# A change to a kernel

A Trainium2 kernel in Tile. Each change is traced through the code before it is run; then its result is given, and at the end why.

## The inputs

From the reference program:

~~~python
D_MODEL = 1024
BATCH = 1
SEQ = 512
DEPTH = 2
N_META = 16
CHUNK = 64
SUB = 16
RET_HEADS = 4
RET_DK = 128
RET_DV = 128
GLA_HEADS = 4
GLA_DK = 64
GLA_DV = 128
GLA_GATE_RANK = 16
GLA_TAU = 16.0
D_FF = 2816
CONV_W = 3
ROPE_BASE = 10000.0
EPS = 1e-6
RET_QK = RET_HEADS * RET_DK
RET_V = RET_HEADS * RET_DV
GLA_QK = GLA_HEADS * GLA_DK
GLA_V = GLA_HEADS * GLA_DV
D_MIX = RET_V + GLA_V
IN_SPLITS = (RET_QK, RET_QK, RET_V, RET_V, GLA_QK, GLA_QK, GLA_V, GLA_V, GLA_GATE_RANK)
IN_WIDTH = 2 * RET_QK + 2 * RET_V + 2 * GLA_QK + 2 * GLA_V + GLA_GATE_RANK
kernel_name = "hybrid_retention_gla_convffn"
_drawn_inputs = setup_inputs
def setup_inputs(seed: int = 0) -> dict:
    key = jax.random.key(seed)
    ks = jax.random.split(key, 18)
    nrm = lambda k, shape, s: jax.random.normal(k, shape, jnp.float32) * s
    gain = lambda k, shape: 1.0 + 0.02 * jax.random.normal(k, shape, jnp.float32)
    return {
        "x": nrm(ks[0], (BATCH, SEQ, D_MODEL), 1.0),
        "meta_tokens": nrm(ks[1], (N_META, D_MODEL), 1.0),
        "pre_mix_norm": gain(ks[2], (DEPTH, D_MODEL)),
        "w_in": nrm(ks[3], (DEPTH, D_MODEL, IN_WIDTH), D_MODEL ** -0.5),
        "gla_gate_w2": nrm(ks[4], (DEPTH, GLA_GATE_RANK, GLA_QK), GLA_GATE_RANK ** -0.5),
        "gla_gate_b": nrm(ks[5], (DEPTH, GLA_QK), 0.1),
        "ret_norm_w": gain(ks[6], (DEPTH, RET_V)),
        "gla_norm_w": gain(ks[7], (DEPTH, GLA_V)),
        "w_out": nrm(ks[8], (DEPTH, D_MIX, D_MODEL), D_MIX ** -0.5),
        "post_mix_norm": gain(ks[9], (DEPTH, D_MODEL)),
        "pre_ffn_norm": gain(ks[10], (DEPTH, D_MODEL)),
        "ffn_up": nrm(ks[11], (DEPTH, D_MODEL, 2 * D_FF), D_MODEL ** -0.5),
        "ffn_conv_w": nrm(ks[12], (DEPTH, CONV_W, 2 * D_FF), CONV_W ** -0.5),
        "ffn_conv_b": nrm(ks[13], (DEPTH, 2 * D_FF), 0.02),
        "ffn_down": nrm(ks[14], (DEPTH, D_FF, D_MODEL), D_FF ** -0.5),
        "post_ffn_norm": gain(ks[15], (DEPTH, D_MODEL)),
    }
def setup_inputs(seed=0):
    import zlib
    import numpy as np
    out = dict(_drawn_inputs(seed))
    spreads = {}
    factors = {'ret_norm_w': 2.885, 'gla_norm_w': 3.08, 'post_ffn_norm': 2.822}
    for name, (base, spread) in spreads.items():
        noise = np.random.default_rng([zlib.crc32(name.encode()), seed]).standard_normal(out[name].shape)
        drawn = base * np.exp(spread * noise) if base else spread * noise
        out[name] = __import__('jax').numpy.asarray(drawn.astype(out[name].dtype))
    for name, factor in factors.items():
        out[name] = (out[name] * factor).astype(out[name].dtype)
    return out
~~~

## The kernel

This version passes the check below. Parts that the changes do not touch are left out, as marked.

~~~python
import math
from contextlib import ExitStack
import concourse.bass as bass
import concourse.tile as tile
from concourse import mybir
from concourse._compat import with_exitstack
F16 = mybir.dt.float16
F32 = mybir.dt.float32
U8 = mybir.dt.uint8
AF = mybir.ActivationFunctionType
ALU = mybir.AluOpType
P = 128
NMETA = 16
SEQ = 512
L = NMETA + SEQ
D = 1024
KD = D // P
DEPTH = 2
INW = 3600
DFF = 2816
KF = DFF // P
NH = 4
# ... lines 23 to 25 left out
CHUNKS = [(0, 128), (128, 128), (256, 128), (384, 128), (512, 16)]
HALF = 256
SPLIT = 232
WN = max(272, L - SPLIT)
LEVELS = [1, 2, 4, 8, 16, 32, 64]
SX = 8.0
SW = 128.0
SA = 8.0
# ... lines 34 to 45 stand in the diff
C_RQ, C_RK, C_RV, C_RG, C_GQ, C_GK, C_GV, C_GR, C_GA = 0, 512, 1024, 1536, 2048, 2304, 2560, 3072, 3584
R_PRE, R_POST, R_PREF, R_POSTF, R_RET, R_GLA, R_GB = 0, 16, 32, 48, 64, 72, 80
NROW = 84
TILES = [("ga", 0)] + [(nm, h) for nm, n in (("gk", 2), ("gq", 2), ("gv", 4)) for h in range(n)]
# ... lines 50 to 61 stand in the diff
    t = pool.tile([shape[0], -(-n * size // CELL) * CELL // size], dt, tag=tag, name=name, **({"bufs": bufs} if bufs else {}))[:, :n]
    names = "abcdef"[: len(shape) - 1]
    return t if len(names) == 1 else t.rearrange(f"p ({' '.join(names)}) -> p {' '.join(names)}", **dict(zip(names, shape[1:])))
class Block:
    def __init__(self, kern, layer, src, nk, c0, w):
        self.kern, self.src, self.nk, self.c0, self.w = kern, src, nk, c0, w
        self.unit = self.st = None
# ... lines 69 to 75 stand in the diff
    def fetch(self):
        if self.unit is not None:
            return
        nc = self.kern.nc
        if self.st is None:
# ... lines 81 to 90 stand in the diff
            for j in range(1, self.unit.shape[2]):
                nc.gpsimd.tensor_copy(out=self.unit[:, :, j], in_=self.unit[:, :, 0])
class Quarter:
    FROM = {"w11": (0, 0), "t1": (0, 1), "t2": (1, 1), "w22": (1, 1), "t3": (0, 1), "w21": (1, 0), "t4": (1, 0)}
    def __init__(self, kern, src, what, kk, nk, acc):
        self.kern, self.src, self.what, self.kk, self.nk, self.acc = kern, src, what, kk, nk, acc
        self.unit = None
        self.ahead = QAHEAD
    def load(self, st=None):
        if st is None:
            st = cell(self.kern.stage, [P, 2, 512], F32, *self.kern.stage_of(DEPTH))
        st = st[:, : self.nk]
        a, b = self.FROM[self.what]
        r0 = (a * HK + self.kk) * P
        load = self.kern.nc.sync.dma_start(st, self.src[r0 : r0 + self.nk * P, 512 * b : 512 * b + 512].rearrange("(k p) c -> p k c", p=P))
        self.kern.tc.keep_in_program_order(load)
        return st
    def fetch(self):
        if self.unit is not None:
            return
        kern, nc, kk = self.kern, self.kern.nc, self.kk
        add = lambda to, x: nc.vector.tensor_tensor(out=to, in0=to, in1=x, op=ALU.add)
        if self.what == "w11":
            x = self.acc["w11", kk] = self.load(kern.w11_place(kk))
        elif self.what == "w22":
            x = self.acc["w22", kk] = self.load()
        elif self.what == "w21":
            x = self.load()
# ... lines 119 to 125 stand in the diff
        nc.vector.scalar_tensor_tensor(out=self.unit[:, 1], in0=x, scalar=SW, in1=self.unit[:, 0], op0=ALU.mult, op1=ALU.subtract)
class Kern:
    def __init__(self, ctx, tc, a):
        self.tc, self.nc, self.a = tc, tc.nc, a
        nc = self.nc
# ... lines 131 to 137 stand in the diff
        self.pmm = pool("pmm", 3, space=bass.MemoryType.PSUM)
# ... lines 139 to 144 stand in the diff
        for _ in range(n):
            i = 0
            while i < len(self.bg):
                try:
                    if next(self.bg[i]) is None:
# ... lines 150 to 153 left out
    def finish(self, gen):
        if gen in self.bg:
            self.bg.remove(gen)
        for _ in gen:
            pass
    def drain(self):
        while self.bg:
            self.tick(TICK)
# ... lines 162 to 168 stand in the diff
        return "stage%d" % layer, "st", STAGES[layer]
# ... lines 170 to 189 stand in the diff
            at += n
# ... lines 191 to 196 stand in the diff
    def first_gains(self, r0):
        nc = self.nc
        pt = self.mx([P, 16], "ptc")
        nc.tensor.transpose(pt, r0[:16, :], self.ident[:16, :16])
        nc.vector.tensor_copy(self.par[:, 0:16], pt)
        nc.vector.tensor_scalar(out=self.pars[:, 0:16], in0=pt, scalar1=SX, scalar2=None, op0=ALU.mult)
    def gains(self):
        nc, a = self.nc, self.a
        rows = [self.g([P, P], F32, "rows") for i in range(5)]
        for nm, off in (("post_mix_norm", R_POST), ("pre_ffn_norm", R_PREF), ("post_ffn_norm", R_POSTF),
                        ("ret_norm_w", R_RET), ("gla_norm_w", R_GLA), ("gla_gate_b", R_GB)):
            n = 2 * a[nm].shape[1] // P
            nc.sync.dma_start(rows[0][off - 16 : off - 16 + n, :], a[nm].rearrange("l (t p) -> (l t) p", p=P))
# ... lines 210 to 215 left out
        n = NROW - 16
        nc.tensor.transpose(pt[:, :n], rows[0][:n, :], self.ident[:n, :n])
        for i in range(4):
            nc.tensor.transpose(pt[:, 96 + 88 * i : 96 + 88 * (i + 1)], rows[1 + i][:88, :], self.ident[:88, :88])
        nc.vector.tensor_copy(self.par[:, 16:], pt[:, :n])
        nc.vector.tensor_scalar(out=self.pars[:, 16:], in0=pt[:, :32], scalar1=SX, scalar2=None, op0=ALU.mult)
        nc.vector.tensor_copy(self.cvec, pt[:, 96 : 96 + 352])
        yield
    def mixer_constants(self):
        nc, a, c = self.nc, self.a, self.const
        mf = self.g([P, len(LEVELS), 64], F32, "maskf")
# ... lines 227 to 241 stand in the diff
        t = self.sm([P, 10], "rs_t")
        r = self.sm([P, 10], "rs_r")
        if not isinstance(eps, float):
            nc.vector.tensor_tensor(out=t[:w, :n], in0=ss, in1=eps, op=ALU.add)
        else:
            nc.vector.tensor_scalar(out=t[:w, :n], in0=ss, scalar1=scale, scalar2=eps, op0=ALU.mult, op1=ALU.add)
        nc.gpsimd.tensor_tensor(out=r[:w, :n], in0=t[:w, :n], in1=self.mhalf[:w, :n], op=ALU.pow)
        return r
    def split(self, dst, src, n0, n1):
        self.nc.scalar.activation(dst[:, 0, n0:n1], src, AF.Copy)
        self.nc.vector.tensor_tensor(out=dst[:, 1, n0:n1], in0=src, in1=dst[:, 0, n0:n1], op=ALU.subtract)
    def token_rstd(self, acc, n0, n1, out):
        nc = self.nc
        n = n1 - n0
        nk = -(-n // P)
        w = -(-n // nk)
        at = [min(i * w, n - w) for i in range(nk)]
        st = self.mx([P, 8], "nst")
        for i, c0 in enumerate(at):
            nc.tensor.matmul(st[:w, i : i + 1], acc[:, c0 : c0 + w], self.ones[:, :1], start=True, stop=True)
        r = self.rstd(st[:w, :nk], nk, 1.0 / D, EPS, w)
        yield
        bc = self.mx([P, WN], "nbc")
        for i, c0 in enumerate(at):
            self.spread(bc[:, c0 : c0 + w], r[:w, i : i + 1], w)
        out.append(bc)
    def sumsq(self, acc, k, src, n, last):
        nc = self.nc
        if k == 0:
            nc.scalar.activation(acc[:, :n], src, AF.Square)
        else:
            sq = self.sm([P, WN], "sq", bufs=3)
            nc.scalar.activation(sq[:, :n], src, AF.Square)
            eng = nc.vector if last else nc.gpsimd
            eng.tensor_tensor(out=acc[:, :n], in0=acc[:, :n], in1=sq[:, :n], op=ALU.add)
    def norms(self, m, acc, xh, n0, n1, rpost, rpre):
        nc = self.nc
        n = n1 - n0
        yield
        out = []
        yield from self.token_rstd(acc, n0, n1, out)
        bc = out[0]
# ... lines 284 to 290 stand in the diff
            if k in (3, 6):
                yield
        yield
        yield from self.token_rstd(acc2, n0, n1, out)
        yield from self.scaled(out[1], xh, n0, n1, rpre)
    def product(self, ps, units, rhs, n0, n1):
# ... lines 297 to 299 left out
        for i, ((w, kk), x) in enumerate(zip(units, rhs)):
            nc.tensor.matmul(ps[:, :n], w[:, 0, kk, :], x[:, 0, n0:n1], start=i == 0, stop=False)
            nc.tensor.matmul(ps[:, :n], w[:, 0, kk, :], x[:, 1, n0:n1], start=False, stop=False)
            nc.tensor.matmul(ps[:, :n], w[:, 1, kk, :], x[:, 0, n0:n1], start=False, stop=i == tot - 1)
            if i % 8 == 7 and i + 1 < tot:
                self.tick(self.rate)
    def load_x(self):
        nc, a = self.nc, self.a
        self.xh = self.next_xh()
        nc.vector.memset(self.ss, 1.0)
        self.xs = []
        for t, (c0, w) in enumerate(CHUNKS):
            xt = [self.g([P, 512], F32, "xt") for _ in range(2)]
            for i in range(2):
# ... lines 314 to 317 left out
                else:
                    nc.sync.dma_start(xt[i][:w, :], a["x"][0, c0 - NMETA : c0 - NMETA + w, sl])
            self.xs.append(xt)
# ... lines 321 to 328 left out
    def start(self):
        nc = self.nc
        rows = self.load_x()
        nc.scalar.activation(self.first, self.mhalf, AF.Square)
        wu = self.mx([P, P], "warm")
        for _ in range(WARM):
# ... lines 335 to 349 left out
    def squares(self, t, y):
        nc = self.nc
        w = CHUNKS[t][1]
        for i in range(2):
            x, acc = self.xs[t][i][:w], self.ss[:w, 2 * t + i : 2 * t + i + 1]
# ... lines 355 to 362 left out
    def first_part(self, k, ys, t0, t1, n0, n1):
# ... lines 364 to 366 left out
        for t in range(t0, t1):
            c0, w = CHUNKS[t]
# ... lines 369 to 373 left out
    def first_xh(self, t0, t1, n0, n1):
# ... lines 375 to 382 left out
        for t, r in zip(range(t0, t1), rs):
            c0, w = CHUNKS[t]
# ... lines 385 to 401 left out
    def raw_h(self, t0, t1, n0, n1):
        nc = self.nc
        for k in range(KD):
            pt = self.mx([P, WN], "pth")
            for t in range(t0, t1):
                c0, w = CHUNKS[t]
# ... lines 408 to 411 left out
    def plan(self):
        a = self.a
        self.blocks, self.key = [], {}
# ... lines 415 to 418 left out
        for l in range(DEPTH):
            for nm, h in TILES:
                add((l, nm, h), a["w_in"][l], KD, *((C_GA, 16) if nm == "ga" else (cols[nm] + P * h, P)))
            for i in range(KD):
                add((l, "out", i), a["w_out"][l], KD, P * i, P)
            for i in range(KF):
                add((l, "upa", i), a["ffn_up"][l], KD, P * i, P)
                add((l, "upg", i), a["ffn_up"][l], KD, DFF + P * i, P)
            if l < DEPTH - 1:
                for i in range(KD):
                    for kk, nk in KPARTS:
                        add((l, "dn", i, kk), a["ffn_down"][l][kk * P : (kk + nk) * P], nk, P * i, P)
            else:
                acc = {}
                for group in PRODUCTS:
                    for kk in range(0, HK, 2):
                        for what in group:
                            self.key[l, "dn", what, kk] = len(self.blocks)
                            self.blocks.append(Quarter(self, a["ffn_down"][l], what, kk, min(2, HK - kk), acc))
    def block(self, *key, ahead=AHEAD):
        i = self.key[key]
        for j in range(i, min(len(self.blocks), i + ahead)):
            if j < i + self.blocks[j].ahead:
                self.blocks[j].fetch()
        return self.blocks[i].unit
    def project(self, u, evac, half, base=0):
        n0, n1 = ((base, SPLIT), (SPLIT, L))[half]
        ps = self.mm([P, WN], "pj")
        self.product(ps, [(u, k) for k in range(KD)], self.xh, n0, n1)
        evac(ps[:, : n1 - n0], n0, n1)
    def project_rank(self, u, out, half):
        nc = self.nc
        n0, n1 = ((0, SPLIT), (SPLIT, L))[half]
        ps = self.mm([P, WN], "pj")
        n = n1 - n0
        for k in range(KD):
            for i in range(2):
                nc.tensor.matmul(ps[:, :n], u[:, k].rearrange("p j i c -> p (j i c)"), self.xh[k][:, i, n0:n1], start=k + i == 0, stop=k + i == KD)
        nc.scalar.activation(out[:, n0:n1], ps[:, :n], AF.Copy, scale=IXW)
    def vt_evac(self, vt):
        return lambda ps, n0, n1: self.nc.scalar.activation(vt[:, n0:n1], ps, AF.Copy, scale=IXW)
    def v_natural(self, vt, ret):
# ... lines 461 to 467 stand in the diff
            nc.tensor.transpose(pt[:, j, :], vt[:, j * P : (j + 1) * P], self.ident)
        nc.tensor.transpose(pt2[:w, :], vt[:, L - w : L], self.ident)
        if ret is None:
            nc.scalar.activation(vn, pt, AF.Copy)
            nc.scalar.activation(vnt, pt2[:w, :], AF.Copy)
        else:
            up = self.decay[:, 0, ret, :]
            for j in range(4):
                nc.scalar.activation(vn[:, j, :], pt[:, j, :], AF.Copy, scale=up[:, j : j + 1])
            nc.scalar.activation(vnt, pt2, AF.Copy, scale=up[:, 4:5])
        return lambda j: vn[:, j, :] if j < 4 else vnt
    def k_natural(self, kT):
# ... lines 480 to 482 left out
        for j in range(4):
            nc.tensor.transpose(pt[:, j, :], kT[:, j * P : (j + 1) * P], self.ident)
        nc.scalar.activation(kn, pt, AF.Copy)
        return kn
    def head_out(self, heads):
        nc = self.nc
        n = len(heads)
        os = [self.mx([P, 4, P], "o") for _ in heads]
        o2s = [self.mx([P, P], "o2") for _ in heads]
        for (intra, _, _, vn, *_), o in zip(heads, os):
            for i in range(4):
                nc.tensor.matmul(o[:, i, :], intra(i), vn(i), start=i == 0, stop=i == 0, skip_group_check=i > 0)
        for i in range(1, 5):
            c0, wi = CHUNKS[i]
            for (_, qT, sn, *_), o, o2 in zip(heads, os, o2s):
                dst = o[:, i, :] if i < 4 else o2[:wi]
                nc.tensor.matmul(dst, qT[:, c0 : c0 + wi], sn[:, i - 1, :], start=i == 4, stop=i < 4, skip_group_check=i < 4)
        for (intra, _, _, vn, *_), o2 in zip(heads, o2s):
            nc.tensor.matmul(o2[:16], intra(4), vn(4), start=False, stop=True)
        src = lambda h, i: os[h][:, i, :] if i < 4 else o2s[h][:16]
        yield
        mv = self.sm([P, n, 5, 2], "mv")
        nc.gpsimd.memset(mv[:, :, 4, :], 1.0)
# ... lines 506 to 512 stand in the diff
        if ret:
            r = self.rstd(mv[:, 0, :, 1], 5, 1.0, self.decay[:, 1, heads[0][-1], :])
        else:
            q = self.sm([P, n, 5], "ms")
            nc.vector.tensor_tensor(out=q, in0=mv[:, :, :, 0], in1=mv[:, :, :, 0], op=ALU.mult)
            nc.vector.tensor_tensor(out=q, in0=q, in1=mv[:, :, :, 1], op=ALU.add)
            r = self.rstd(q.rearrange("p h i -> p (h i)"), 5 * n, 1.0, EPS * 64.0)
# ... lines 520 to 526 stand in the diff
                to = on[:, i, :] if i < 4 else ont
                rr = r[:wi, 5 * h + i : 5 * h + i + 1]
                if ret:
                    nc.vector.tensor_scalar(out=to, in0=src(h, i), scalar1=mv[:wi, h, i, 0:1], scalar2=rr, op0=ALU.subtract, op1=ALU.mult)
                else:
                    nc.vector.tensor_scalar(out=to, in0=src(h, i), scalar1=rr, scalar2=None, op0=ALU.mult)
        for (on, ont), (*_, wcol, gate, slot, _) in zip(onvs, heads):
            while gate[0] is None:
                yield "waits"
            merged = self.merged[slot] = self.g([P, 2, L], F16, "merged")
            for t0, t1, n0, n1 in [(0, 2, 0, HALF), (2, 5, HALF, L)]:
                yield
                pt = self.mx([P, WN], "pto")
                for t in range(t0, t1):
                    c0, w = CHUNKS[t]
                    nc.tensor.transpose(pt[:, c0 - n0 : c0 - n0 + w], on[:, t, :] if t < 4 else ont, self.ident[:w, :w])
                t = self.sm([P, WN], "tmp")
                w = n1 - n0
                nc.vector.scalar_tensor_tensor(out=t[:, :w], in0=pt[:, :w], scalar=self.par[:, wcol : wcol + 1], in1=gate[0][:, n0:n1],
                                               op0=ALU.mult, op1=ALU.mult)
                self.split(merged, t[:, :w], n0, n1)
    def rope(self, ps, dst, n0, n1):
        nc = self.nc
        n = n1 - n0
        b = self.sm([P, WN], "tmp")
        nc.vector.tensor_tensor(out=dst[:, n0:n1], in0=ps, in1=self.cosT[:, n0:n1], op=ALU.mult)
        nc.scalar.activation(b[0:64, :n], ps[64:128], AF.Copy)
        nc.scalar.activation(b[64:128, :n], ps[0:64], AF.Copy)
        nc.vector.tensor_tensor(out=b[:, :n], in0=b[:, :n], in1=self.sinT[:, n0:n1], op=ALU.mult)
        nc.gpsimd.tensor_tensor(out=dst[:, n0:n1], in0=dst[:, n0:n1], in1=b[:, :n], op=ALU.add)
# ... lines 557 to 563 stand in the diff
        nc.tensor.matmul(pst, kT[:, L - P : L], qT[:, 512:528], start=True, stop=True)
        nc.vector.tensor_tensor(out=dg, in0=ps, in1=self.tri[:, None, :P].to_broadcast([P, 4, P]), op=ALU.mult)
        nc.vector.tensor_tensor(out=dt, in0=pst, in1=self.tri[:, P:], op=ALU.mult)
        yield
        res["kn"] = self.k_natural(kT)
        res["in"] = lambda i: dg[:, i, :] if i < 4 else dt
        yield
    def ret_states(self, kn, vn, res):
        nc = self.nc
        sn = res["sn"] = self.g([P, 4, P], F32, "sn")
        ps = self.mx([P, P], "kv")
        for c in range(4):
            nc.tensor.matmul(ps, kn[:, c, :], vn(c), start=c == 0, stop=True, skip_group_check=c > 0)
            nc.scalar.activation(sn[:, c, :], ps, AF.Copy)
            if c % 2:
                yield
    def gla_states(self, kn, tot, vn, res):
        nc = self.nc
        sn = res["sn"] = self.g([P, 4, P], F32, "sn")
        ps = self.mx([P, 4, P], "kv")
# ... lines 584 to 587 left out
        nc.scalar.activation(sn[:, 0, :], ps[:, 0, :], AF.Copy)
# ... lines 589 to 592 left out
    def gate_logits(self, l, gaT):
        nc = self.nc
        nbs, es = [[self.g([P, L], F32, nm) for _ in range(2)] for nm in ("nl", "ne")]
        parts = [(pr, n0, n1, self.mx([P, WN], "z")) for n0, n1 in ((0, SPLIT), (SPLIT, L)) for pr in range(2)]
        for i, (pr, n0, n1, z) in enumerate(parts):
            rows = slice(32 * i, 32 * i + 32)
            nc.tensor.matmul(z[:, : n1 - n0], self.w2[rows, pr * P : (pr + 1) * P], gaT[rows, n0:n1], start=True, stop=True)
        for pr, n0, n1, z in parts:
            col = R_GB + 2 * l + pr
            bias, zz = self.par[:, col : col + 1], z[:, : n1 - n0]
            nc.scalar.activation(es[pr][:, n0:n1], zz, AF.Abs, bias=bias)
            nc.vector.tensor_scalar(out=nbs[pr][:, n0:n1], in0=zz, scalar1=bias, scalar2=0.0, op0=ALU.add, op1=ALU.min)
        return list(zip(nbs, es))
    def gla_decay(self, nb, e, res):
        nc = self.nc
        yield
        nc.scalar.activation(e, e, AF.Exp, scale=-1.0)
# ... lines 610 to 612 left out
        a = res["a"] = self.g([P, L], F32, "a")
        nc.scalar.activation(a, nb, AF.Exp, scale=0.25 / TAU)
# ... lines 615 to 617 left out
    def level_scores(self, li, x, dg, dt):
        nc = self.nc
        lv = LEVELS[li]
        v = lambda t: t.rearrange("p (b two l) -> p b two l", two=2, l=lv)
        pbs = [self.mx([P, 512], "lps") for _ in range(2)]
        for c in range(5 if lv <= 8 else 4):
            c0, w = CHUNKS[c]
            for i, j in ((0, 0), (0, 1), (1, 0)):
                for h in range(2):
                    hs = slice(64 * h, 64 * h + 64)
                    q = v(x[hs, j, c0 : c0 + w])[:, :, 1, :]
                    dst = pbs[h][:, 64 * c : 64 * c + 64] if c < 4 else pbs[h][:16, 256:264]
                    nc.tensor.matmul(dst, x[hs, i, c0 : c0 + w], q, start=(i, j) == (0, 0), stop=i == 1)
        for h in range(2):
            pb = pbs[h]
            ps, pst = pb[:, :256].rearrange("p (c t) -> p c t", c=4), pb[:16, 256:264]
            if lv == 64:
                nc.vector.copy_predicated(dg[h][:, :, 64:128], self.mask[:, li, None, :].to_broadcast([P, 4, 64]), ps)
            else:
                o4 = dg[h].rearrange("p c (b two l) -> p c b two l", two=2, l=lv)[:, :, :, 1, :]
                m4 = self.mask[:, li, None, :].rearrange("p o (b l) -> p o b l", l=lv).to_broadcast([P, 4, 64 // lv, lv])
                nc.vector.copy_predicated(o4, m4, ps.rearrange("p c (b l) -> p c b l", l=lv))
            if lv <= 8:
                o4 = dt[:, h].rearrange("p (b two l) -> p b two l", two=2, l=lv)[:, :, 1, :]
                m4 = self.mask[:16, li, :8].rearrange("p (b l) -> p b l", l=lv)
                nc.vector.copy_predicated(o4, m4, pst.rearrange("p (b l) -> p b l", l=lv))
    def gla_scores(self, kq, a, res):
# ... lines 645 to 651 stand in the diff
            for h in range(2):
                hs = slice(64 * h, 64 * h + 64)
                dst = pss[h][:, c, :] if c < 4 else ptl[h][:16]
                nc.tensor.matmul(dst, kT[hs, c0 : c0 + w], qT[hs, c0 : c0 + w], start=True, stop=True)
        for h in range(2):
            nc.vector.tensor_tensor(out=dg[h], in0=pss[h], in1=idb, op=ALU.mult)
            nc.vector.tensor_tensor(out=dt[:, h], in0=ptl[h][:16], in1=self.ident[:16, :16], op=ALU.mult)
        yield
        nc.vector.tensor_tensor(out=qT, in0=qT, in1=a, op=ALU.mult)
        tots = self.g([P, L], F32, "tots")
        tot, toff = a, 0
        xs = {}
        for step in range(len(LEVELS) + 1):
            if step < len(LEVELS):
                lv = LEVELS[step]
                n = L if lv <= 8 else 512
                nb = n // (2 * lv)
                v = lambda t: t.rearrange("p (b two l) -> p b two l", two=2, l=lv)
                x = xs[step] = self.g([P, 2, n], F16, "lvx")
                k0 = v(kT[:, :n])
                p0, b0, t0, l0 = [list(d) for d in k0.ap]
                both = bass.AP(tensor=k0.tensor, offset=k0.offset, ap=[p0, b0, [L + lv, 2], l0])
                nc.scalar.activation(v(x[:, 0]), both, AF.Copy)
# ... lines 675 to 685 left out
            yield
        res["kn"], res["tot"] = self.k_natural(kT), tot
        res["in"] = [lambda i: dg[0][:, i, :] if i < 4 else dt[:, 0, :], lambda i: dg[1][:, i, :] if i < 4 else dt[:, 1, :]]
        yield
# ... lines 690 to 697 stand in the diff
        out, vnat, gates = {}, {}, {("gr", h): [None] for h in range(4)} | {("rg", h): [None] for h in range(4)}
        def evac(nm, h):
            def f(ps, n0, n1):
                if (nm, h) not in out:
                    out[nm, h] = self.g([P, L], F32, nm)
                    if base and nm in ("rq", "gr", "rg"):
                        nc.gpsimd.memset(out[nm, h][:, :base], 0.0)
                t = out[nm, h]
                if nm in ("rk", "rq"):
                    self.rope(ps, t, n0, n1)
                else:
                    nc.scalar.activation(t[:, n0:n1], ps, AF.Silu if nm in gates_n else AF.Copy, scale=IXW)
# ... lines 710 to 716 stand in the diff
                nc.gpsimd.memset(kq[pr][:, 1, :base], 0.0)
        def gla(pr):
            res = {}
            yield from self.gla_decay(*logits[pr], res)
            yield from self.gla_scores(kq[pr], res["a"], res)
            heads = (2 * pr, 2 * pr + 1)
# ... lines 723 to 725 left out
            yield from self.head_out([(res["in"][h], kq[pr][64 * h : 64 * h + 64, 1, :], res["sn"][64 * h : 64 * h + 64], vnat["gv", hd],
# ... lines 727 to 734 left out
        def vtr(key):
            yield
            vnat[key] = self.v_natural(out[key], key[1] if key[0] == "rv" else None)
            yield
        def done(nm, h):
            if (nm, h) == ("gq", 1):
# ... lines 741 to 743 left out
            elif nm in ("gv", "rv"):
                self.bg.insert(0, vtr((nm, h)))
            elif nm == "rq":
                self.spawn(ret(h))
            elif nm in gates_n:
# ... lines 749 to 757 stand in the diff
            else:
                self.project(self.block(l, nm, h), evac(nm, h), half, base if nm in ("rq", "gq", "gr", "rg") else 0)
            if half:
                done(nm, h)
            self.tick(TICK)
        self.rate = 1
        self.drain()
    def halves(self, l):
# ... lines 766 to 772 stand in the diff
        for n0, n1 in self.halves(l):
            acc = self.sm([P, WN], "acc", bufs=4)
            for ct in range(KD):
# ... lines 776 to 783 stand in the diff
        self.finish(gens[0])
        self.xh, self.later = xh, gens[1]
    def ffn_up(self, l):
        nc = self.nc
        base = 0 if l < DEPTH - 1 else 14
        lo = 0 if l < DEPTH - 1 else NMETA
        av = []
        us = {}
        def conv(u, c, col):
            ci = lambda i: 88 + (l * 3 + i) * 44 + col
            nc.scalar.activation(c[:, lo:L], u[:, lo:], AF.Identity, scale=self.cvec[:, ci(2) : ci(2) + 1],
                                 bias=self.cvec[:, l * 44 + col : l * 44 + col + 1])
            for i in (1, 0):
                d = 2 - i
                to = c[:, max(lo, d) :]
                nc.vector.scalar_tensor_tensor(out=to, in0=u[:, max(lo, d) - d : L - d], scalar=self.cvec[:, ci(i) : ci(i) + 1],
                                               in1=to, op0=ALU.mult, op1=ALU.add)
        def one(key, i, half):
# ... lines 802 to 808 stand in the diff
            nc.scalar.activation(u[:, n0:n1], ps[:, : n1 - n0], AF.Copy, scale=IXW)
            self.tick()
        pend = []
        keep, parts = {}, {nm: [None] * HK for nm in ("x11", "x12", "x22", "s1", "s2", "s3", "s4")}
        def quarters(col, ca, cg):
            halves = lambda t: t[:, lo:].rearrange("p (h n) -> p h n", h=2)
# ... lines 815 to 825 stand in the diff
                sub(f[:, 1], f[:, 0], f[:, 2])
                groups = [(f[:, :2], ("x11", "s3"), "early")]
            else:
                f, e = cell(self.keep, [P, 5, HT], F32, "kl", "kl", 2), keep["f"][:, j]
                nc.vector.scalar_tensor_tensor(out=f[:, :2], in0=halves(ca), scalar=SA, in1=halves(cg), op0=ALU.mult, op1=ALU.mult)
# ... lines 831 to 833 left out
                groups = [(f[:, 2:], ("s1", "s2", "s4"), "sums"), (f[:, :2], ("x12", "x22"), "late")]
            for src, names, to in groups:
                t = keep[to][:, j] if to == "sums" else keep[to][:, j].rearrange("p (i n) t -> p i n t", i=2)
                nc.scalar.activation(t[:, 0], src, AF.Copy)
                nc.vector.tensor_tensor(out=t[:, 1], in0=src, in1=t[:, 0], op=ALU.subtract)
# ... lines 839 to 846 stand in the diff
            flush()
            pend.append((col, ca, cg))
        def flush():
            while pend:
                col, ca, cg = pend.pop()
                if l == DEPTH - 1:
# ... lines 853 to 861 stand in the diff
                one("upg", i, half)
                if half:
                    finish(i)
            if half == 0:
                self.finish(self.later)
        for i in range(ULEAD, KF):
            for half in range(2):
                one("upa", i, half)
                one("upg", i, half)
            finish(i)
        flush()
# ... lines 873 to 879 stand in the diff
        gens = []
        for g in range(2):
            for half, (n0, n1) in enumerate(hv):
                for ct in range(4 * g, 4 * g + 4):
                    ps = self.mm([P, WN], "pd")
                    units = []
                    for kk, nk in KPARTS:
# ... lines 887 to 894 stand in the diff
                    self.finish(gens[-1])
        self.finish(gens[0])
# ... lines 897 to 902 stand in the diff
        ys = [[self.g([P, 512], F32, "yo") for _ in range(2)] for _ in range(4)]
        ss = self.sso
        def multiply(*products):
            for kk in range(0, HK, 2):
                for what, x, pss, more in products:
                    u = self.block(l, "dn", what, kk)
                    for s, ps in pss.items():
                        for k in range(kk, min(kk + 2, HK)):
                            xa, xb = (x[k][:, i, P * s : P * s + P] for i in range(2))
                            mm = lambda x, w, **kw: nc.tensor.matmul(ps, x, w, skip_group_check=more, **kw)
                            mm(xa, u[:, 0, k - kk, :], start=k == 0 and not more, stop=False)
                            mm(xa, u[:, 1, k - kk, :], start=False, stop=False)
                            mm(xb, u[:, 0, k - kk, :], start=False, stop=k == HK - 1)
                self.tick()
        def copies(pss):
            out = []
            for ps in pss.values():
                out.append(self.g([P, 512], F32, "part"))
                nc.scalar.activation(out[-1], ps, AF.Copy, scale=IAW)
            return out
        def result(t, i, ps, y, sign=1.0, op=ALU.add):
            src, scale = ps, IAW
            if y is not None:
                src, scale = ys[t][i], 1.0
                nc.vector.scalar_tensor_tensor(out=src, in0=ps, scalar=sign * IAW, in1=y, op0=ALU.mult, op1=op)
            sq = self.g([P, 512], F32, "sqo")
            nc.scalar.activation(sq, src, AF.Square, scale=scale, accum_out=ss[:, 2 * t + i : 2 * t + i + 1])
            nc.vector.scalar_tensor_tensor(out=ys[t][i], in0=src, scalar=scale, in1=gbc[i], op0=ALU.mult, op1=ALU.mult)
        def final(t):
            s = self.sm([P, 1], "sst")
            nc.vector.tensor_tensor(out=s, in0=ss[:, 2 * t : 2 * t + 1], in1=ss[:, 2 * t + 1 : 2 * t + 2], op=ALU.add)
# ... lines 934 to 938 left out
        def residual(t):
            c0 = NMETA + P * t
            hps[t] = []
            for i in range(2):
                hp = self.mx([P, 4, P], "hp")
                for k in range(4):
                    nc.tensor.transpose(hp[:, k, :], self.h[:, 4 * i + k, c0 : c0 + P], self.ident)
# ... lines 946 to 968 left out
    def run(self):
# ... lines 970 to 974 left out
        for gen in (self.later, self.gains(), self.mixer_constants(), self.raw_h(0, 2, 0, HALF)):
            self.spawn(gen)
        for l in range(DEPTH):
            self.mixer(l)
            self.out_proj(l)
            av = self.ffn_up(l)
# ... lines 981 to 990 left out
def _constants():
    import numpy as np
    c = {"c_ident": np.eye(P, dtype=np.float32)}
    half = 64
# ... lines 995 to 1003 left out
    key = s[:, :, None] + np.array([0, P, 2 * P, 3 * P, L - P])
# ... lines 1005 to 1028 left out
~~~

## The check

Each version is built for the chip and then run in the instruction-level simulator with its race detector on. The run must end, and the outputs must be finite and agree with the reference within bounds. A version can fail by a data race, a semaphore race, a deadlock, NaN or inf, wrong values, a read of memory that it has not written, or a refusal by the build. The simulator fills memory that was never written with NaN and refuses most reads of bytes that still belong to an earlier tile. Tile gives a tile its slot at its first write; tiles of one tag take their slots in the order in which the code first writes them, while other ready work may be reordered; a deadlock over slots is found when the kernel is built.

## Change 1, to the kernel above

~~~diff
--- before.py
+++ after.py
@@ -34,12 +34,12 @@
 IXW = 1.0 / (SX * SW)
 IW = 1.0 / SW
 TICK = 2
-STAGES = (8, 5)
+STAGES = (6, 5)
 UNITS = 10
 SLOTS = 41
 AHEAD = 10
-LEAD = 7
-ULEAD = 5
+LEAD=(7,9)
+ULEAD = 4
 MIX = (3, 7)
 WARM = 20
 IAW = 1.0 / (SA * SW)
@@ -50,12 +50,14 @@
 TILES += [(nm, 2 * i + j) for i in range(2) for nm in ("rk", "rq", "rv") for j in range(2)]
 TILES += [(nm, h) for nm in ("gr", "rg") for h in range(4)]
 QAHEAD = 8
-WFIRST = 6
+WFIRST = 4
 HK = KF // 2
 HT = SEQ // 2
 PRODUCTS = (("w11", "t1"), ("t2",), ("w22", "t3"), ("w21",), ("t4",))
 KPARTS = ((0, 8), (8, 8), (16, 6))
 CELL = 1056
+KINDS = (("rs_t", 10, 4), ("rs_r", 10, 4), ("sst", 1, 4))
+MIXKINDS = (("vnt", P, 6), ("mv", 20, 4), ("bst", 6, 8), ("ms", 10, 4), ("ont", P, 8), ("dgrt", 16, 4), ("dgt", 32, 2))
 def cell(pool, shape, dt, tag, name, bufs=None):
     n = math.prod(shape[1:])
     size = 2 if dt == F16 else 4
@@ -69,7 +71,10 @@
         self.ahead = 99
         self.layer = layer
     def load(self):
-        st = self.st = cell(self.kern.stage, [P, self.nk, self.w], F32, *self.kern.stage_of(self.layer))
+        if self.w < P:
+            st = self.st = self.kern.rank.rearrange("p (k c) -> p k c", c=self.w)
+        else:
+            st = self.st = cell(self.kern.stage, [P, KD, self.w], F32, *self.kern.stage_of(self.layer))[:, : self.nk]
         load = self.kern.nc.sync.dma_start(st, self.src[:, self.c0 : self.c0 + self.w].rearrange("(k p) c -> p k c", p=P))
         if self.layer:
             self.kern.tc.keep_in_program_order(load)
@@ -81,10 +86,10 @@
             self.load()
         st = self.st
         if self.w < P:
-            self.unit = cell(self.kern.wpool, [P, self.nk, P // (2 * self.w), 2, self.w], F16, "unit", "unit")
+            self.unit = cell(self.kern.wpool, [P, self.nk, P // (2 * self.w), 2, self.w], F16, "unit", "unit", UNITS)
             u = self.unit[:, :, 0].rearrange("p k i c -> p i k c")
         else:
-            u = self.unit = cell(self.kern.wpool, [P, 2, self.nk, self.w], F16, "unit", "unit")
+            u = self.unit = cell(self.kern.wpool, [P, 2, KD, self.w], F16, "unit", "unit", UNITS)[:, :, : self.nk]
         nc.scalar.activation(u[:, 0], st, AF.Copy, scale=SW)
         nc.vector.scalar_tensor_tensor(out=u[:, 1], in0=st, scalar=SW, in1=u[:, 0], op0=ALU.mult, op1=ALU.subtract)
         if self.w < P:
@@ -119,7 +124,7 @@
         else:
             x = self.acc.pop(("w22", kk)) if self.what == "t3" else self.acc["w11", kk]
             add(x, self.load())
-        self.unit = cell(kern.wpool, [P, 2, 2, 512], F16, "unit", "unit")[:, :, : self.nk]
+        self.unit = cell(kern.wpool, [P, 2, 2, 512], F16, "unit", "unit", UNITS)[:, :, : self.nk]
         high = nc.scalar.activation(self.unit[:, 0], x, AF.Copy, scale=SW)
         if self.what in ("w11", "t1"):
             kern.tc.keep_in_program_order(high)
@@ -131,7 +136,7 @@
         pool = lambda name, bufs, **kw: ctx.enter_context(tc.tile_pool(name=name, bufs=bufs, **kw))
         self.const = pool("const", 1)
         self.stage = pool("stage", 1)
-        self.wpool = pool("wpool", UNITS)
+        self.wpool = pool("wpool", 1)
         self.gen = pool("gen", SLOTS)
         self.keep = pool("keep", 12)
         self.small = pool("small", 4)
@@ -139,6 +144,7 @@
         self.pmx = pool("pmx", 5, space=bass.MemoryType.PSUM)
         self.bg = []
         self.rate = 1
+        self.rings = {}
     def spawn(self, gen):
         self.bg.append(gen)
     def tick(self, n=1):
@@ -162,7 +168,7 @@
     def g(self, shape, dt=F32, name="g"):
         return cell(self.gen, shape, dt, "g", name)
     def next_xh(self):
-        xh = self.keep.tile([P, KD, 2, L], F16, tag="xh", name="xh", bufs=1)
+        xh = self.xroom.bitcast(F16).rearrange("p (k i n) -> p k i n", k=KD, i=2)
         return [xh[:, k] for k in range(KD)]
     def stage_of(self, layer):
         layer = min(layer, DEPTH - 1)
@@ -170,20 +176,31 @@
     def w11_place(self, kk):
         if kk < WFIRST:
             return cell(self.keep, [P, 2, 512], F32, "w11", "w11", WFIRST // 2)
-        if kk == WFIRST:
-            self.wrest = self.keep.tile([P, HK - WFIRST, 512], F32, tag="xh", name="wrest", bufs=1)
-        return self.wrest[:, kk - WFIRST : min(kk + 2, HK) - WFIRST]
+        rest = self.xroom[:, : (HK - WFIRST) * 512].rearrange("p (k c) -> p k c", c=512)
+        return rest[:, kk - WFIRST : min(kk + 2, HK) - WFIRST]
     def sm(self, shape, name, dt=F32, bufs=None):
-        return self.small.tile(shape, dt, tag=name, name=name, **({"bufs": bufs} if bufs else {}))
+        if name not in self.rings:
+            return self.small.tile(shape, dt, tag=name, name=name, **({"bufs": bufs} if bufs else {}))
+        room, at, size, count, used = self.rings[name]
+        self.rings[name][-1] += 1
+        at += used % count * size
+        t = room[: shape[0], at : at + math.prod(shape[1:])]
+        names = "abc"[: len(shape) - 1]
+        return t if len(names) == 1 else t.rearrange(f"p ({' '.join(names)}) -> p {' '.join(names)}", **dict(zip(names, shape[1:])))
+    def ring(self, room, kinds):
+        at = 0
+        for name, size, count in kinds:
+            self.rings[name] = [room, at, size, count, 0]
+            at += size * count
     def mm(self, shape, name="mm"):
         return self.pmm.tile(shape, F32, tag="mm", name=name)
     def mx(self, shape, name="mx"):
         return self.pmx.tile(shape, F32, tag="mx", name=name)
     def constants(self):
         nc, a, c = self.nc, self.a, self.const
-        widths = (("h", KD * L), ("ident", P), ("ones", P), ("mhalf", 10), ("par", NROW), ("pars", 48), ("cvec", 4 * 88), ("ss", 10), ("first", 10),
-                  ("mask", len(LEVELS) * 16), ("decay", 2 * NH * 5), ("sso", 8))
-        every = c.tile([P, sum(n for _, n in widths)], F32, name="every")
+        widths = (("h", KD * L), ("xroom", KD * L), ("ident", P), ("ones", P), ("mhalf", 10), ("par", NROW), ("pars", 48), ("cvec", 4 * 88), ("ss", 10), ("first", 10),
+                  ("w2", 256), ("rank", KD * 16), ("tri", P + 16), ("mask", len(LEVELS) * 16), ("decay", 2 * NH * 5), ("sso", 8), ("rooms", sum(n * c for _, n, c in KINDS)))
+        every = cell(c, [P, sum(n for _, n in widths)], F32, "every", "every")
         at = 0
         for nm, n in widths:
             setattr(self, nm, every[:, at : at + n])
@@ -191,6 +208,7 @@
         self.h = self.h.rearrange("p (k n) -> p k n", k=KD)
         self.mask = self.mask.bitcast(U8).rearrange("p (l c) -> p l c", l=len(LEVELS))
         self.decay = self.decay.rearrange("p (a h c) -> p a h c", a=2, h=NH)
+        self.ring(self.rooms, KINDS)
         nc.gpsimd.memset(self.ones, 1.0)
         nc.gpsimd.memset(self.mhalf, -0.5)
         nc.sync.dma_start(self.ident, a["c_ident"])
@@ -227,15 +245,12 @@
         nc.sync.dma_start(mf, a["c_mask"].rearrange("p (l c) -> p l c", l=len(LEVELS)))
         nc.gpsimd.tensor_copy(out=self.mask, in_=mf)
         nc.sync.dma_start(self.decay, a["c_decay"])
+        nc.sync.dma_start(self.tri, a["c_tri"])
         yield
     def tables(self):
         nc, a = self.nc, self.a
-        self.cosT = self.g([P, L], F32, "cosT")
-        self.sinT = self.g([P, L], F32, "sinT")
-        self.tri = self.g([P, P + 16], F32, "tri")
         nc.sync.dma_start(self.cosT, a["c_cos"])
         nc.sync.dma_start(self.sinT, a["c_sin"])
-        nc.sync.dma_start(self.tri, a["c_tri"])
         yield
     def rstd(self, ss, n, scale, eps, w=P):
         nc = self.nc
@@ -284,7 +299,7 @@
         acc2 = self.sm([P, WN], "acc", bufs=4)
         for k in range(KD):
             t = self.sm([P, WN], "tmp")
-            nc.vector.scalar_tensor_tensor(out=t[:, :n], in0=m[k][:, n0:n1], scalar=self.par[:, rpost + k : rpost + k + 1],
+            nc.vector.scalar_tensor_tensor(out=t[:, :n], in0=m[:, k, n0:n1], scalar=self.par[:, rpost + k : rpost + k + 1],
                                            in1=bc[:, :n], op0=ALU.mult, op1=ALU.mult)
             nc.gpsimd.tensor_tensor(out=self.h[:, k, n0:n1], in0=self.h[:, k, n0:n1], in1=t[:, :n], op=ALU.add)
             self.sumsq(acc2, k, self.h[:, k, n0:n1], n, True)
@@ -461,7 +476,7 @@
         nc = self.nc
         vn = self.g([P, 4, P], F32, "vn")
         w = 16 if ret is None else P
-        vnt = self.sm([w, P], "vnt", bufs=6)
+        vnt = self.sm([w, P], "vnt")
         pt = self.mx([P, 4, P], "ptv")
         pt2 = self.mx([P, P], "ptv2")
         for j in range(4):
@@ -506,7 +521,7 @@
         for h in range(n):
             for i in range(5):
                 wi = CHUNKS[i][1]
-                st = self.sm([P, 6], "bst", bufs=8)
+                st = self.sm([P, 6], "bst")
                 nc.vector.bn_stats(out=st[:wi], in_=src(h, i))
                 nc.vector.bn_aggr(out=mv[:wi, h, i, :], in_=st[:wi])
         ret = heads[0][-1] is not None
@@ -520,7 +535,7 @@
         yield
         onvs = []
         for h in range(n):
-            on, ont = self.g([P, 4, P], F32, "on"), self.sm([16, P], "ont", bufs=8)
+            on, ont = self.g([P, 4, P], F32, "on"), self.sm([16, P], "ont")
             onvs.append((on, ont))
             for i in range(5):
                 wi = CHUNKS[i][1]
@@ -557,7 +572,7 @@
     def ret_scores(self, kT, qT, res):
         nc = self.nc
         dg = self.g([P, 4, P], F32, "dgr")
-        dt = self.sm([P, 16], "dgrt", bufs=4)
+        dt = self.sm([P, 16], "dgrt")
         ps, pst = self.mx([P, 4, P], "rs"), self.mx([P, 16], "rst")
         for c in range(4):
             nc.tensor.matmul(ps[:, c, :], kT[:, c * P : (c + 1) * P], qT[:, c * P : (c + 1) * P], start=True, stop=True)
@@ -645,7 +660,7 @@
         nc = self.nc
         kT, qT = kq[:, 0, :], kq[:, 1, :]
         dg = [self.g([P, 4, P], F32, "dg") for _ in range(2)]
-        dt = self.sm([16, 2, 16], "dgt", bufs=2)
+        dt = self.sm([16, 2, 16], "dgt")
         idb = self.ident[:, None, :].to_broadcast([P, 4, P])
         pss, ptl = [self.mx([P, 4, P], "d0") for _ in range(2)], [self.mx([P, 16], "ptl") for _ in range(2)]
         for c, (c0, w) in enumerate(CHUNKS):
@@ -690,8 +705,10 @@
     def mixer(self, l):
         nc = self.nc
         self.merged = [None] * KD
+        room = cell(self.keep, [P, 6 * L + sum(n * c for _, n, c in MIXKINDS)], F32, "av", "room", 1)
+        self.cosT, self.sinT = room[:, 4 * L : 5 * L], room[:, 5 * L : 6 * L]
+        self.ring(room[:, 6 * L :], MIXKINDS)
         gaT = self.g([P, L], F32, "gaT")
-        self.w2 = self.g([P, 256], F32, "w2")
         for i in range(8):
             nc.sync.dma_start(self.w2[16 * i : 16 * (i + 1), :], self.a["gla_gate_w2"][l])
         logits = []
@@ -710,7 +727,7 @@
             return f
         base = 0 if l < DEPTH - 1 else 14
         gates_n = ("gr", "rg")
-        kq = [cell(self.gen, [P, 2, L], F32, "kq", "kq", 2) for _ in range(2)]
+        kq = [room[:, 2 * L * pr : 2 * L * (pr + 1)].rearrange("p (i n) -> p i n", i=2) for pr in range(2)]
         for pr in range(2):
             out["gk", pr], out["gq", pr] = kq[pr][:, 0, :], kq[pr][:, 1, :]
             if base:
@@ -749,9 +766,10 @@
                 gates[nm, h][0] = out[nm, h]
         self.spawn(self.tables())
         self.rate = TICK
-        seq = [(t, 0) for t in TILES[:LEAD]] + [(t, 1) for t in TILES[:LEAD]] + [(t, hf) for t in TILES[LEAD:] for hf in range(2)]
+        lead = LEAD[l]
+        seq = [(t, 0) for t in TILES[:lead]] + [(t, 1) for t in TILES[:lead]] + [(t, hf) for t in TILES[lead:] for hf in range(2)]
         for i, ((nm, h), half) in enumerate(seq):
-            if i == LEAD:
+            if i == lead:
                 self.finish(self.later)
             if nm == "ga":
                 self.project_rank(self.block(l, nm, h), gaT, half)
@@ -766,7 +784,9 @@
         return ((0 if l < DEPTH - 1 else 14, SPLIT), (SPLIT, L))
     def out_proj(self, l):
         nc = self.nc
-        m = [self.g([P, L], F32, "m") for _ in range(KD)]
+        size = KD * L if l < DEPTH - 1 else HK * 2 * HT
+        self.room = cell(self.keep, [P, size], F32, "m%d" % l, "m", 1)
+        m = self.room[:, : KD * L].rearrange("p (k n) -> p k n", k=KD)
         xh = self.next_xh()
         order = [4, 5, 6, 7, 0, 1, 2, 3]
         gens = []
@@ -776,8 +796,8 @@
                 u = self.block(l, "out", ct)
                 ps = self.mm([P, WN], "po")
                 self.product(ps, [(u, k) for k in order], [self.merged[k] for k in order], n0, n1)
-                nc.scalar.activation(m[ct][:, n0:n1], ps[:, : n1 - n0], AF.Copy, scale=IW)
-                self.sumsq(acc, ct, m[ct][:, n0:n1], n1 - n0, ct == KD - 1)
+                nc.scalar.activation(m[:, ct, n0:n1], ps[:, : n1 - n0], AF.Copy, scale=IW)
+                self.sumsq(acc, ct, m[:, ct, n0:n1], n1 - n0, ct == KD - 1)
                 self.tick()
             gens.append(self.norms(m, acc, xh, n0, n1, R_POST + 8 * l, R_PREF + 8 * l))
             self.finish(gens[-1])
@@ -802,7 +822,7 @@
             n0, n1 = self.halves(l)[half]
             unit = self.block(l, key, i)
             if half == 0:
-                us[key, i] = self.g([P, L], F32, "u")
+                us[key, i] = cell(self.gen, [P, L], F32, "u", "u", 2 * ULEAD)
             u = us[key, i]
             ps = self.mm([P, WN], "pu")
             self.product(ps, [(unit, k) for k in range(KD)], self.xh, n0, n1)
@@ -815,11 +835,12 @@
             sub = lambda out, x, y: nc.vector.tensor_tensor(out=out, in0=x, in1=y, op=ALU.subtract)
             j = col % HK
             if col == 0:
-                big = lambda n, dt, nm: self.keep.tile([P, HK, n, HT], dt, tag=nm, name=nm, bufs=1)
-                keep.update(f=big(3, F32, "fk"), early=big(4, F16, "fa"))
+                f = cell(self.keep, [P, 5, HK, HT], F32, "fk", "fk", 1)
+                view = lambda t, n: t.rearrange("p n j t -> p (n j t)").rearrange("p (j n t) -> p j n t", j=HK, n=n)
+                keep.update(f=view(f[:, :3], 3), early=view(f[:, 3:].bitcast(F16), 4))
                 keep["sums"] = keep["f"].rearrange("p j n t -> p j (n t)").bitcast(F16).rearrange("p j (i n t) -> p j i n t", i=2, n=3)
             if col == HK:
-                keep["late"] = self.keep.tile([P, HK, 4, HT], F16, tag="fb", name="fb", bufs=1)
+                keep["late"] = self.room.bitcast(F16)[:, : HK * 4 * HT].rearrange("p (j n t) -> p j n t", j=HK, n=4)
             if col < HK:
                 f = keep["f"][:, j]
                 nc.vector.scalar_tensor_tensor(out=f[:, 0::2], in0=halves(ca), scalar=SA, in1=halves(cg), op0=ALU.mult, op1=ALU.mult)
@@ -839,8 +860,7 @@
                 for i, nm in enumerate(names):
                     parts[nm][j] = t[:, :, i]
         def finish(col):
-            ca = self.g([P, L], F32, "ca")
-            cg = self.g([P, L], F32, "cg")
+            ca, cg = (cell(self.gen, [P, L], F32, "c", nm, 2) for nm in ("ca", "cg"))
             conv(us.pop(("upa", col)), ca, col)
             nc.scalar.activation(ca[:, lo:], ca[:, lo:], AF.Gelu_apprx_tanh)
             conv(us.pop(("upg", col)), cg, KF + col)
@@ -853,9 +873,10 @@
                     quarters(col, ca, cg)
                     continue
                 nc.vector.scalar_tensor_tensor(out=cg[:, lo:], in0=ca[:, lo:], scalar=SA, in1=cg[:, lo:], op0=ALU.mult, op1=ALU.mult)
-                t = self.g([P, 2, L], F16, "ffa")
-                self.split(t, cg[:, lo:], lo, L)
-                av.append(t)
+                if col == 0:
+                    keep["av"] = self.keep.tile([P, KF, 2, L], F16, tag="av", name="av", bufs=1)
+                self.split(keep["av"][:, col], cg[:, lo:], lo, L)
+                av.append(keep["av"][:, col])
         for half in range(2):
             for i in range(ULEAD):
                 one("upa", i, half)
@@ -873,7 +894,7 @@
         return av or parts
     def ffn_down(self, l, av):
         nc = self.nc
-        m = [self.g([P, L], F32, "m") for _ in range(KD)]
+        m = self.keep.tile([P, KD, L], F32, tag="m", name="m", bufs=1)
         xh = self.next_xh()
         accs = [self.sm([P, WN], "acc", bufs=4) for _ in range(2)]
         hv = ((0, SPLIT), (SPLIT, L))
@@ -887,8 +908,8 @@
                         u = self.block(l, "dn", ct, kk, ahead=12 if half == 0 else AHEAD)
                         units += [(u, k) for k in range(nk)]
                     self.product(ps, units, av, n0, n1)
-                    nc.scalar.activation(m[ct][:, n0:n1], ps[:, : n1 - n0], AF.Copy, scale=IAW)
-                    self.sumsq(accs[half], ct, m[ct][:, n0:n1], n1 - n0, ct == KD - 1)
+                    nc.scalar.activation(m[:, ct, n0:n1], ps[:, : n1 - n0], AF.Copy, scale=IAW)
+                    self.sumsq(accs[half], ct, m[:, ct, n0:n1], n1 - n0, True)
                     self.tick()
                 if g == 1:
                     gens.append(self.norms(m, accs[half], xh, n0, n1, R_POSTF + 8 * l, R_PRE + 8 * (l + 1)))
@@ -897,6 +918,7 @@
         self.xh, self.later = xh, gens[1]
     def last_down(self, l, av):
         nc = self.nc
+        c0 = (HK - WFIRST) * 512
         gbc = [self.g([P, 512], F32, "gbc") for _ in range(2)]
         for i in range(2):
             nc.gpsimd.dma_start(gbc[i], self.a["post_ffn_norm"][l : l + 1, 512 * i : 512 * (i + 1)].to_broadcast([P, 512]))
~~~

### Trace

1. The diff, in order.
- Constants: `STAGES` becomes (6, 5), `LEAD` becomes (7, 9), `ULEAD` 4, `WFIRST` 4; `KINDS` and `MIXKINDS` are new.
- `Block`: 16-wide blocks load into `self.kern.rank`; others get a full-width `st` and `unit` sliced to `nk`; `UNITS` moves to the `unit` tag.
- `next_xh`: a view of the constant `xroom`, in place of a tile of tag `xh`. `w11_place`: also a view of `xroom`, in place of a tile of tag `xh`.
- `sm`/`ring`: some small tiles become rotating columns of one room.
- `constants`, `mixer_constants`, `tables`: `xroom`, `w2`, `rank`, `tri` and `rooms` join `every`.
- `mixer`: `room` (tag `av`) holds `kq`, `cosT`, `sinT` and rings. `out_proj`, `ffn_down`: `m` becomes one tile.
- `ffn_up`: `u` and `c` tags; `f` merged; `late` in `self.room`; `av` in `keep`. `last_down`: a `c0`.

2. `Block` widths. `rank` has KD*16 = 128 columns, viewed as (k=8, c=16), matching a [P, 8, 16] load. For `dn` with nk = 6, `unit` is [P, 2, 8, 128] cut to 6 in dim 2; `product` reads only `kk` in `range(nk)`. The second layer's rank load overwrites bytes that the first layer's fetch consumed earlier in program order, and Tile keeps that WAR. Closed by `u[:, 0], st` being traced in the same `fetch`.

3. Rings. `mv` uses n*5*2 = 20 columns at most, the declared size; `bst` 6, `ms` 10, `ont` and `vnt` 128, `dgt` 2*16 = 32, `dgrt` 16, `rs_t` and `rs_r` 10. `at += used % count * size` stays inside each kind. A value overwritten while a later reader still needs it would be wrong silently. `vnt` with six places is the longest lived; its exact number alive depends on the spawn order in left-out lines, so this stays open at low weight.

4. `LEAD[l]`: for l = 1, `TILES[:9]` are ga, gk0-1, gq0-1, gv0-3. `if i == lead: self.finish(self.later)` runs before the first half-1 entry at index 9. Half-0 projections read columns below SPLIT only. Closed.

5. `xroom` as `xh`. Size is KD*L = 4224 fp32 columns = 16896 B; the F16 view is (8, 2, 528), also 16896 B. `out_proj` makes the new `xh` over the same bytes as the old one. Does anything still need the old? All mixer projections were traced before `out_proj`, and `out_proj` multiplies `self.merged`. `norms` writes the new half through `self.scaled(out[1], xh, ...)` afterwards. Closed for that handover. For `ffn_down` likewise: its products read `av`.

6. `xroom` as the place for `w11`. Formerly `self.wrest` was a separate tile of tag `xh`, bufs=1: its first write waited for the release of the `xh` tile, so the old bytes survived to their last reader even if the load was traced earlier. Now both are views of one constant tile, so only program order decides which value a reader gets. When is the load traced relative to the last read of `xh`?

7. Block positions in layer 1. `plan` adds `upa i`, `upg i` for i = 0..21, then the quarters. Let U be the index of `upg` 21. The first group is ("w11", "t1"), so the quarters are U+1 = w11 kk=0, U+2 = t1 kk=0, U+3 = w11 kk=2, U+4 = t1 kk=2, U+5 = w11 kk=4, U+6 = t1 kk=4, U+7 = w11 kk=6.

8. Lookahead. `for j in range(i, min(len(self.blocks), i + ahead))` with AHEAD = 10 and `if j < i + self.blocks[j].ahead` with QAHEAD = 8. First trip that touches quarters: i + 7 must reach U+1, so i = U-6 (`upg` 18) fetches w11 kk=0, which goes to tag `w11` as 0 < 4. At i = U-4 (`upg` 19) j reaches U+3: w11 kk=2, still tag `w11`. At i = U-2 (`upg` 20) j reaches U+5: w11 kk=4. Now `kk < WFIRST` is 4 < 4, false, so `w11_place(4)` returns `rest[:, 0:2]`, the first 1024 fp32 columns of `xroom`, bytes 0 to 4095. At i = U (`upg` 21) j reaches U+7: w11 kk=6, `rest[:, 2:4]`, bytes 4096 to 8191.

9. What is traced after it. In `one`, `unit = self.block(l, key, i)` precedes `self.product(ps, ..., self.xh, n0, n1)`. So at `upg` 20, half 0, the DMA into bytes 0-4095 comes first in program order, then the matmuls read `xh[0]` (bytes 0-2111) and `xh[1]` (2112-4223). Half 1 of `upa` 20 and `upg` 20, and all of columns 21, follow as well. Is `self.xh` really that memory here? `out_proj` sets `xh = self.next_xh()` and ends with `self.xh, self.later = xh, gens[1]`; `next_xh` is `self.xroom.bitcast(F16)`. Yes, and nothing copies it out.

10. Would something hold the load back? `keep_in_program_order(load)` ties the load to program order, which is the harmful order. Tile makes the DMA wait for earlier reads of the bytes and the later matmuls wait for the DMA: ordered accesses, no race, but the matmuls then read `ffn_down` weights. The lookahead in the passing constants also traced its kk=6 load before `upg` 21's product, and the separate tile was what protected that read; the bytes now have no such protection.

11. Which kind of wrong value? The fp32 weights have scale 2816**-0.5, about 0.019. Read as fp16, the high half has exponent bits near 01111, finite. The low half is mantissa bits, nearly uniform, so its exponent field is 31 in about one element of 32: inf or NaN. A contraction spans 128 partitions, so about half the token columns meet several such elements. On a chip, NaN would reach `ps`, then `u` by `AF.Copy`, then the conv, Gelu and quarter sums, and so the output. The t1 fetch's `add(x, self.load())` also alters the bytes but not the kind of fault.

12. Other places. `late` in `self.room`: `m1` holds max(4224, 11*512 = 5632) columns, and 11*4*256 F16 = 5632 fp32 columns, exact; its readers, the norms, are finished before column 11. The `f` merge: 5*11*256 columns, 3 parts fp32 and 2 parts F16 (4 of F16), exact. `u` with 2*ULEAD = 8 slots: four pairs are live in the lead loop, popped by `finish` before the next pair's write. Closed. The `c` tag has two slots; `flush()` precedes `pend.append`, but `ca`, `cg` of the next column are written before the flush of the previous one, since `finish` runs `conv` first. Does that close a cycle with two slots? The pool's tag is `c` with bufs 2 while names differ; where `flush()` stands relative to `conv` includes left-out lines: the first diff line after `finish(col)` shows `conv(us.pop(("upa", col)), ca, col)`, and `flush()` comes just before `pend.append((col, ca, cg))`.

13. Correction to step 12's suspicion: the lines between `conv(... cg ...)` and that `flush()` include left-out work only by diff context, which shows both convs before it. With a first-write slot rule, `ca` of column 1 would need a slot while column 0's `ca`, `cg` still await their `split`, unless `pend` is flushed earlier; `conv(us.pop(("upg", col)), cg, KF + col)` is followed at once by `flush()` and `pend.append`.  `ca` of column 1 therefore waits for the release that column 0's flush brings. Those flush instructions need only `ca` and `cg` of column 0 and slots of other tags, so they are ready work that Tile may schedule ahead of the waiting `conv`. No cycle is shown by the printed lines.

14. Space: the pools hold many tags whose lifetimes decide the room, and several shapes are left out, so no total can be formed; a refusal or a slot deadlock at build remains possible.

15. Weighing. The certain fault is the traced order of `load` into `xroom` at `upg` 20 before the matmuls of `upg` 20 to `upg` 21 read `xh[0]` and `xh[1]`; it holds on every schedule, since Tile enforces exactly that order. A build failure over space is only possible. The forecast is that the version builds, and that non-finite numbers from fp32 bits read as fp16 appear in the last layer's `ffn_up`.

Verdict before the run: it produces NaN or inf (chance of passing: 4 in 100).

### Result

The version produced NaN or inf.

~~~text
NonfiniteError: every_79 has 480 nan elements, 1.7201834862385321%
~~~

## Trying a fix

Step 9, with step 8, names the fault. In the message, 480 NaN at 1.7202% means 27904 elements, 128 × 218. That width is 14 to `SPLIT` = 232, the last layer's half 0 of `xh` in `every`. Low fp32 halves would give about 436 NaN.

~~~diff
--- before.py
+++ after.py
@@ -50,5 +50,5 @@
 TILES += [(nm, 2 * i + j) for i in range(2) for nm in ("rk", "rq", "rv") for j in range(2)]
 TILES += [(nm, h) for nm in ("gr", "rg") for h in range(4)]
-QAHEAD = 8
+QAHEAD = 5
 WFIRST = 4
 HK = KF // 2
~~~

At `upg` 21 the lookahead now ends at U+4, `t1` kk=2, in tag `w11`. The first load into `xroom`, U+5, comes at the block call for U+1, after the last printed `xh` product. Room sizes stay and fewer units are held early. The risk is a later fault in `last_down`, or a ring reused too soon, which the NaN hid. Chance of passing: 83 in 100.

The patched version passed the check.

The pass confirms that keeping the `xroom` loads out of `ffn_up` is enough here; nothing was run on a chip. The patch cures the fault: the first load into `xroom` is now traced after the last product of `ffn_up`. It gives up some lookahead on every quarter, though of the quarters that use `xroom` only `w11` and `t1` of kk=4 and `w11` of kk=6 (U+5 to U+7) were fetched inside `ffn_up`. Another place to mend is the `ahead` of the first group's quarters with kk from `WFIRST` up, `w11` and `t1` together, since a `t1` fetch reads the `acc` entry that its `w11` fetch makes. The change's `WFIRST = 4`, `xroom` and rings all stay.

## Why change 1 failed

The deciding rule comes from the code: two views of one constant tile have no slot to wait for, so the traced order of load and product alone decides which bytes the matmuls read. Before the change, the separate `wrest` tile of tag `xh` with `bufs=1` had to wait for the release of the `xh` tile. The order is well synchronised but wrong, so a chip would compute with the same bytes.

The trace in hindsight. The forecast was right, and steps 8 to 10 decided it. Step 12's remark that the place of `flush()` relative to `conv` "includes left-out lines" is corrected in step 13: it follows the second `conv` directly.

The failing run already settles the space doubt of step 14 and the two-slot doubt of tag `c` in steps 12 and 13, since the version built and ran. The patched version keeps the two slots of tag `c` and the six places of `vnt`, and it passed. Step 3's doubt about `vnt`, which rested on left-out spawn lines, did not come true in that run.

To carry over. When two tiles that took turns in one slot become views of one constant tile, find the first write of the later user in traced order, prefetch lookahead included, and check that it follows the last read of the earlier user; the wait for a slot's release no longer protects it.
